# A change to a kernel

A Trainium2 kernel in raw Bass. Each change is traced through the code before it is run; then its result is given, and at the end why.

## The inputs

From the reference program:

~~~python
D_MODEL = 1024
BATCH = 1
SEQ = 1024
DEPTH = 1
CHUNK = 64
Q_BLOCK = 128
HEAD_DIM = 64
N_HEADS_A = 8
N_HEADS_B = 8
IDX_HEADS = 8
IDX_DIM = 64
TOPK_MAX = 256
ROPE_DIM = HEAD_DIM // 4
ROPE_THETA = 500000.0
N_GROUPS = 4
EXPERTS_PER_GROUP = 8
N_EXPERTS = N_GROUPS * EXPERTS_PER_GROUP
TOPK_IN_GROUP = 2
D_EXPERT = 512
EXPERT_BLOCK = 128
RMS_EPS = 1e-6
NEG_INF = -1e30
ATTN_SCALE = HEAD_DIM ** -0.5
IDX_SCALE = IDX_DIM ** -0.5
W_IN_SPLITS = (N_HEADS_A * HEAD_DIM, HEAD_DIM, HEAD_DIM, IDX_HEADS * IDX_DIM, IDX_DIM, IDX_HEADS,
               N_HEADS_B * HEAD_DIM, N_HEADS_B * HEAD_DIM, N_HEADS_B * HEAD_DIM, N_HEADS_B,
               D_MODEL, D_MODEL)
W_IN_COLS = sum(W_IN_SPLITS)
kernel_name = 'hybrid_dsa_fox_hiermoe_adaln_block'
_drawn_inputs = setup_inputs
def setup_inputs(seed: int = 0) -> dict:
    key = jax.random.key(seed)
    ks = jax.random.split(key, 24)
    L, D = DEPTH, D_MODEL
    def nrm(k, shape, scale):
        return jax.random.normal(k, shape, jnp.float32) * scale
    x = nrm(ks[0], (BATCH, SEQ, D), 1.0)
    c = nrm(ks[1], (BATCH, D), 1.0)
    start = jax.random.randint(ks[2], (BATCH, 1), 0, 64, dtype=jnp.int32) * CHUNK
    positions = (start + jnp.arange(SEQ, dtype=jnp.int32)[None, :]).astype(jnp.int32)
    return {
        'x': x,
        'c': c,
        'positions': positions,
        'w_mod': nrm(ks[3], (L, D, 6 * D), D ** -0.5),
        'b_mod': nrm(ks[4], (L, 6 * D), 0.02),
        'g_mix': 1.0 + nrm(ks[5], (L, D), 0.02),
        'w_in': nrm(ks[6], (L, D, W_IN_COLS), D ** -0.5),
        'b_forget': 2.0 + nrm(ks[7], (L, N_HEADS_B), 0.5),
        'w_out_a': nrm(ks[8], (L, N_HEADS_A * HEAD_DIM, D), (N_HEADS_A * HEAD_DIM) ** -0.5),
        'w_out_b': nrm(ks[9], (L, N_HEADS_B * HEAD_DIM, D), (N_HEADS_B * HEAD_DIM) ** -0.5),
        'w_out': nrm(ks[10], (L, D, D), D ** -0.5),
        'g_ffn': 1.0 + nrm(ks[11], (L, D), 0.02),
        'w_group': nrm(ks[12], (L, D, N_GROUPS), D ** -0.5),
        'b_group': nrm(ks[13], (L, N_GROUPS), 0.01),
        'w_router': nrm(ks[14], (L, D, N_EXPERTS), D ** -0.5),
        'b_router': nrm(ks[15], (L, N_EXPERTS), 0.01),
        'w_e_gate': nrm(ks[16], (L, N_EXPERTS, D, D_EXPERT), D ** -0.5),
        'w_e_up': nrm(ks[17], (L, N_EXPERTS, D, D_EXPERT), D ** -0.5),
        'w_e_down': nrm(ks[18], (L, N_EXPERTS, D_EXPERT, D), D_EXPERT ** -0.5),
        'g_final': 1.0 + nrm(ks[19], (D,), 0.02),
    }
def setup_inputs(seed=0):
    import zlib
    import numpy as np
    out = dict(_drawn_inputs(seed))
    spreads = {}
    factors = {'b_group': 6.754, 'b_router': 4.293, 'g_final': 2.839}
    for name, (base, spread) in spreads.items():
        noise = np.random.default_rng([zlib.crc32(name.encode()), seed]).standard_normal(out[name].shape)
        drawn = base * np.exp(spread * noise) if base else spread * noise
        out[name] = __import__('jax').numpy.asarray(drawn.astype(out[name].dtype))
    for name, factor in factors.items():
        out[name] = (out[name] * factor).astype(out[name].dtype)
    return out
~~~

## The kernel

This version passes the check below. Parts that the changes do not touch are left out, as marked.

~~~python
from contextlib import ExitStack
import numpy as np
import concourse.bass as bass
from concourse import mybir
F32 = mybir.dt.float32
F32R = mybir.dt.float32r
BF16 = mybir.dt.bfloat16
F16 = mybir.dt.float16
I32 = mybir.dt.int32
ALU = mybir.AluOpType
ACT = mybir.ActivationFunctionType
AX = mybir.AxisListType
ds = bass.ds
P = 128
D = 1024
S = 1024
KT = D // P
TT = S // P
HD = 64
NH = 8
PAIRS = NH // 2
# ... lines 22 to 32 left out
DQ = D // NT
# ... lines 34 to 44 left out
U = 1024
# ... lines 46 to 50 left out
NSB = TT - B0
WB = [(b + 1) * P for b in range(TT)]
MOFF = [P * b * (b + 1) // 2 for b in range(TT)]
MTOT = P * TT * (TT + 1) // 2
UNITS = [("b", p, b) for p in range(PAIRS) for b in range(TT - 1, -1, -1)]
UNITS += [("a", p, b) for p in range(PAIRS) for k in range(TT // 2) for b in (TT - 1 - k, k)]
N_B, N_U = PAIRS * TT, 2 * PAIRS * TT
TILES = [b for _, _, b in UNITS[N_B:N_B + TT]]
LEAD = 3
PJ_AT = {0: 0, 1: 1, 2: 2, 3: 3, 5: 4, 7: 5}
SCORE_PAIRS = (TT - TOPK // P) * NH // 2
PIECE_AFTER = [0, 0, 0, 0, 3, 5, 7, 9, 11, 13, 15, 17, 18, 20, 22, 23]
# ... lines 63 to 69 stand in the diff
GROUP_AT = [0]
TURN_AT = [0]
for _n in range(N_U):
    GROUP_AT.append(GROUP_AT[-1] + len(key_groups(_n)))
# ... lines 74 to 79 stand in the diff
    def up(self, ins, by=1):
        ins.then_inc(self.sem, by)
        self.n += by
        return self.now()
    def now(self):
        return self.n if self.i is None else self.i * self.per + self.n
    def enter(self, i, per):
        self.i, self.per, self.n0 = i, per, self.n
    def leave(self, rounds):
        assert self.n - self.n0 == self.per, (self.n - self.n0, self.per)
        self.n = self.n0 + self.per * rounds
        self.i = None
def build(nc, x, c, positions, w_mod, b_mod, g_mix, w_in, b_forget, w_out_a, w_out_b, w_out, g_ffn,
# ... lines 93 to 96 left out
    h2_d = nc.dram_tensor("h2_rows", (S, D), F32).ap()
    y_d = nc.dram_tensor("sum_rows", (S + P, D), F32).ap()
# ... lines 99 to 101 left out
    with ExitStack() as ctx:
# ... lines 103 to 106 left out
        ident = sb("ident", [P, P])
# ... lines 108 to 113 left out
        def at(u, n, shape=None):
            a = arena[:, int(u * U):int(u * U) + n]
            if shape is not None:
                names = " ".join(f"a{k}" for k in range(len(shape)))
                a = a.rearrange(f"p ({names}) -> p {names}", **{f"a{k}": s for k, s in enumerate(shape)})
            return a
        ps = ctx.enter_context(nc.psum_tensor("ps", [P, 8, 512], F32))
# ... lines 121 to 128 left out
        sil = sm(KT)
# ... lines 130 to 141 left out
        xs = at(37, 8 * U, [TT, D])
# ... lines 143 to 148 left out
        acc = [at(49, U), at(50, U)] + [at(45 + j, U) for j in range(4)]
# ... lines 150 to 178 left out
        vall = [at(u, U, [TT, P]) for u in (42, 12)]
        wB = [at(u, U, [KT, P]) for u in (15, 13, 41)]
        lg_b = [[at(u, U) for u in s] for s in ((30, 31), (32, 33), (34, 35), (36, 14))]
        lg_a = [[at(u, U) for u in s] for s in ((30, 31), (34, 34.5), (32, 33), (35, 35.5))]
        pT_b = [at(43 + j / 2, 512) for j in range(4)]
        pT_a = [at(u, 512) for u in (36, 36.5, 14, 14.5)]
        oT = [[at(u, U) for u in (25, 29, 24, 27)], [at(37 + p, U) for p in range(PAIRS)]]
        junk = [at(49 + j / 2, 512).bitcast(BF16) for j in range(2)]
        eqt, pre, selt = at(11, U), at(13, U), at(42, U)
        nmax = sm(16)
        wqa = [at(8 + k / 2, 512) for k in range(6)] + [at(50, 512), at(50.5, 512)]
# ... lines 190 to 196 stand in the diff
              for z in range(2)]
        eg = [at(34 + z, U) for z in range(2)]
        mT = at(16, 8 * U, [KT, S])
        wout = at(26, 8 * U, [KT, D])
        h_hi = [rounded[u][:] for u in (41, 42, 43, 44, 49, 50, 15, 36)]
        h_lo = [rounded[kt][:] for kt in range(KT)]
        w_hi = [[rounded[30 + 2 * z + g][:] for g in range(2)] for z in range(2)]
        w_lo = [[rounded[8 + 3 * z + g][:] for g in range(2)] for z in range(2)]
        x1 = at(0, 8 * U, [TT, D])
        ytmp = [at(42 + z, U) for z in range(2)]
        sqj = at(44, 512).bitcast(BF16)
# ... lines 208 to 247 left out
        w_dn = [at(u, 4 * U, [FE // P, D]) for u in (34, 38, 28)]
# ... lines 249 to 259 left out
        gfin = acc[2]
        bmb_in = sem("bmb_in")
        mbc_ps = sem("mbc_ps")
        mbc_ok = sem("mbc_ok")
# ... lines 264 to 327 left out
        pj_out = sem("pj_out")
# ... lines 329 to 334 left out
        pt_copied = sem("pt_copied")
# ... lines 336 to 339 left out
        qa_tm = sem("qa_tm")
        qa_rope = sem("qa_rope")
        qa_half = sem("qa_half")
        c_in = sem("c_in")
# ... lines 344 to 347 left out
        consts = sem("consts")
# ... lines 349 to 356 left out
        ssq_ok = sem("ssq_ok")
# ... lines 358 to 361 left out
        modp_ok = sem("modp_ok")
# ... lines 363 to 387 left out
        def logits(n):
            return (lg_b if n < N_B else lg_a)[n % 4]
        def pT_of(n, g):
            return (pT_b if n < N_B else pT_a)[g % 4]
        block = ctx.enter_context(nc.Block())
        @block.sync
        def _(sp):
            sp.dma_start(rows_c[0:KT, :], c.rearrange("o (t p) -> (o t) p", p=P)).then_inc(c_in, 16)
            for t in range(TT):
                sp.dma_start(xs[:, t, :], x_v[t]).then_inc(x_in[t], 16)
            sp.dma_start(rows_bg[0:16, :], b_mod[0, 0:2 * D].rearrange("(t p) -> t p", p=P)).then_inc(p_in, 16)
            sp.dma_start(rows_bg[16:24, :], g_mix[0].rearrange("(t p) -> t p", p=P)).then_inc(p_in, 16)
            sp.dma_start(rows_p[0:TT, :], positions[0].rearrange("(t p) -> t p", p=P)).then_inc(p_in, 16)
            sp.dma_start(bfb, b_forget[0:1, :].to_broadcast([P, NH])).then_inc(p_in, 16)
            for k in range(4):
                sp.dma_start(mod1[k], w_mod_v[:, k % 2 * 4:k % 2 * 4 + 4, k // 2 * D:(k // 2 + 1) * D]).then_inc(mod_in[k], 16)
            for k in range(2):
                kts = slice(4 * k, 4 * k + 4)
                sp.dma_start(wcat[:, kts, 0:W_F], w_in_v[:, kts, C_KA:C_KA + W_F]).then_inc(wi_in[k], 16)
            sp.dma_start(wcat[:, :, W_F:W_N], w_in_v[:, :, C_F:C_F + NH], allow_slow_non_contiguous=True).then_inc(bmb_in, 16)
            sp.dma_start(wB[0], w_in_v[:, :, C_QB:C_QB + P]).then_inc(wb_in[0], 16)
# ... lines 409 to 414 stand in the diff
            for j in range(1, 3):
                if j == 1:
                    sp.wait_ge(ip_ps, TT)
                else:
                    sp.wait_ge(acc_ok, 10)
                sp.dma_start(wB[j], w_in_v[:, :, (C_QB, C_KB, C_VB)[j]:(C_QB, C_KB, C_VB)[j] + P]).then_inc(wb_in[j], 16)
            for kt in range(0, KT, 2):
                sp.dma_start((at(8, 3 * U, [6, 512]) if kt < 6 else at(50, U, [2, 512]))[:, kt % 6:kt % 6 + 2, :],
                             w_in_v[:, kt:kt + 2, C_QA:C_QA + 512]).then_inc(wqa_in, 16)
            sp.wait_ge(cumt_sb, 1)
            sp.dma_start(cum_d, cumT[0:NH, :]).then_inc(cum_out, 16)
            sp.wait_ge(cum_out, 16)
            def bias_rows(p):
                for z in range(2):
                    sp.dma_start(bias[p % 2][z], cum_d[2 * p + z:2 * p + z + 1, :].to_broadcast([P, S])).then_inc(row_in[p % 2], 16)
# ... lines 430 to 432 left out
            sp.wait_ge(rel_ps, N_IU)
            bias_rows(0)
            bias_rows(1)
            for p in range(PAIRS - 1):
                for j in range(2):
                    sp.wait_ge(pj_ps, 6 * p + 2 * j + 2)
                    weights_b(p + 1, j)
                if p >= 1:
                    sp.wait_ge(lg_done, 2 * TT * p)
                    bias_rows(p + 1)
                sp.wait_ge(pj_ps, 6 * p + 6)
# ... lines 444 to 451 stand in the diff
                sp.dma_start(wO[z][1], w_in_v[:, :, ds(m * P + C_GB, P)]).then_inc(wo_in[z], 16)
                sp.dma_start(wO[z][2], w_out_a[0].rearrange("(t q) n -> q t n", q=P)[:, :, ds(m * P, P)]).then_inc(wo_in[z], 16)
                sp.dma_start(wO[z][3], w_out_b[0].rearrange("(t q) n -> q t n", q=P)[:, :, ds(m * P, P)]).then_inc(wo_in[z], 16)
            sp.wait_ge(mbc_ok, 9)
            for z in range(2):
                weights_o(z, z)
            with sp.Fori(0, KT // 2 - 1) as i:
                for z in range(2):
                    sp.wait_ge(yab_ps, 4 * i + 2 * z + 2)
                    sp.wait_ge(g_ps, 4 * i + 2 * z + 2)
                    weights_o(2 * i + 2 + z, z)
# ... lines 463 to 472 left out
            sp.dma_start(bgr[:, 0:NG], b_group[0:1, :].to_broadcast([P, NG])).then_inc(r_in, 16)
            sp.dma_start(bgr[:, NG:NG + NE], b_router[0:1, :].to_broadcast([P, NE])).then_inc(r_in, 16)
# ... lines 475 to 493 left out
            sp.dma_start(gfin, g_final.rearrange("(o n) -> o n", o=1).to_broadcast([P, D])).then_inc(gf_in, 16)
# ... lines 495 to 519 left out
        def _(pool):
            chain = Tally(pool_chain)
            def link(ins):
                pool.wait_ge(pool_chain, chain.up(ins))
            for j in range(HALF):
                pool.memset(invf[:, j:j + 1], float(np.float32(THETA) ** np.float32(-2 * j / ROPE))).then_inc(freq_ok, 1)
            for b in range(NSB):
                pool.memset(wm[:, b:b + 1], float(WB[B0 + b] - TOPK + 1)).then_inc(freq_ok, 1)
            pool.memset(ident[:], 0.0).then_inc(pool_chain, 1)
            pool.memset(upper[:], 1.0).then_inc(pool_chain, 1)
            pool.memset(ones[:], 1.0).then_inc(consts, 1)
            chain.n = 2
            pool.wait_ge(pool_chain, 2)
            pool.affine_select(out=ident[:], in_=ident[:], compare_op=ALU.not_equal, fill=1.0, base=0,
                               pattern=[[-1, P]], channel_multiplier=1).then_inc(consts, 1)
            pool.affine_select(out=upper[:], in_=upper[:], compare_op=ALU.is_ge, fill=0.0, base=0,
# ... lines 536 to 541 stand in the diff
                    pool.wait_ge(it_ps, t - 1)
                for j, col in enumerate((P_KI, P_KA)):
                    for z in range(2):
                        chain.up(pool.tensor_copy(ktm[t % 2][:, j, z * HD + ROPE:(z + 1) * HD],
                                                  kraw[t % 2][:, col + ROPE:col + HD]))
                chain.up(pool.tensor_copy(va[:, t, :], kraw[t % 2][:, P_VA:P_VA + HD]))
                chain.up(pool.tensor_scalar(wi[:, t, :], kraw[t % 2][:, P_WI:P_WI + NH], float(np.float32(NH ** -0.5)), None, ALU.mult))
                pool.wait_ge(pool_chain, chain.now())
                pool.tensor_tensor(fall[:, t, :], kraw[t % 2][:, P_F:P_F + NH], bfb, ALU.add).then_inc(k_spread, 1)
            pool.wait_ge(ip_ps, TT)
            link(pool.memset(sc[:, 0:MOFF[B0]], 0.0))
            for b in range(B0):
                pool.memset(sc[0:CHUNK, MOFF[b] + WB[b] - CHUNK:MOFF[b] + WB[b]], NEG).then_inc(win_ok, 1)
            for n in range(N_B):
# ... lines 556 to 617 left out
        def _(act):
            act.wait_ge(mrow_ps, 1)
            act.activation(sil, ps[:, 7, 16:16 + KT], ACT.Exp, scale=-1.0).then_inc(silu_e, 1)
            def square(t):
                act.wait_ge(x_in[t], 16)
                if t >= 2:
                    act.wait_ge(ssq_ok, t - 1)
                act.activation(sq_out[t % 2], xs[:, t, :], ACT.Square, accum_out=ssq[:, t:t + 1]).then_inc(ssq_ok, 1)
            def turned_x(t):
                act.wait_ge(xt_ps, 2 * t + 1)
                act.activation(hT[:, 0:4, t * P:(t + 1) * P], ps[:, 2 * t % 6, :].rearrange("p (j m) -> p j m", j=4), ACT.Copy).then_inc(xt_act, 1)
# ... lines 629 to 637 left out
            for i, bank in enumerate((6, 4)):
                act.wait_ge(mrow_ps, i + 3)
                act.activation(mrow[i][0:1, :], ps[0:1, bank, :], ACT.Copy).then_inc(mrow_ok, 1)
# ... lines 641 to 647 left out
            act.wait_ge(consts, 3)
            def project_out(t):
# ... lines 650 to 656 left out
                act.activation(kraw[t % 2][:, P_KI:P_KA], second[:, W_KI - 512:W_N - 512], ACT.Copy).then_inc(q_copied, 1)
                act.activation(kraw[t % 2][:, P_KA:P_N], first[:, W_KA:W_QI], ACT.Copy).then_inc(q_copied, 1)
                act.activation(q_rows[:, 0:512 - W_QI], first[:, W_QI:512], ACT.Copy).then_inc(q_copied, 1)
                act.activation(q_rows[:, 512 - W_QI:512], second[:, 0:W_KI - 512], ACT.Copy).then_inc(q_copied, 1)
            def turned_out(t):
                act.wait_ge(it_ps, t + 1)
                act.activation(qiT[:, :, t * P:(t + 1) * P], ps[:, 4 + t % 2, :].rearrange("p (j m) -> p j m", j=4),
                               ACT.Copy).then_inc(it_copied, 1)
                act.activation(kT[:, :, t * P:(t + 1) * P], ps[:, 6 + t % 2, 0:2 * P].rearrange("p (j m) -> p j m", j=2),
                               ACT.Copy).then_inc(it_copied, 1)
# ... lines 667 to 683 left out
            def pj_evac(p, g):
                act.wait_ge(pj_ps, 6 * p + g + 1)
                j, half = g // 2, g % 2
                if p == 0 and g == 4:
                    act.wait_ge(acc_ok, 10)
                if j < 2:
                    dst = raw[p % 2][j][:, half * 512:(half + 1) * 512]
                else:
                    dst = vall[p % 2][:, 4 * half:4 * half + 4, :].rearrange("q a n -> q (a n)")
                act.activation(dst, ps[:, 7, :], ACT.Copy, scale=float(HD ** -0.5) if j == 1 else 1.0).then_inc(pj_out, 1)
            def exps(n):
                b = UNITS[n][2]
                for z in range(2):
                    buf, u = logits(n)[z][:, 0:WB[b]], 2 * (n % TT) + z
                    act.wait_ge(lg_done, 2 * n + z + 1)
                    act.activation(buf, buf, ACT.Exp, bias=nmax[:, u:u + 1], scale=-1.0, accum_out=rs[:, u:u + 1]).then_inc(p_done, 1)
            def scaled(n, z):
                b = UNITS[n][2]
                buf, u = logits(n)[z][:, 0:WB[b]], 2 * (n % TT) + z
                act.wait_ge(r_ok, n + 1)
                act.activation(buf, buf, ACT.Copy, scale=rinv[:, u:u + 1]).then_inc(n_done, 1)
            def turned(n, f):
                g, k, keys = GROUP_AT[n] + f, TURN_AT[n] + f, key_groups(n)[f]
# ... lines 707 to 713 stand in the diff
                    act.wait_ge(t_done, qa_turn_at(i - 2) + 1)
                act.activation(atm[i % 2].rearrange("p h d -> p (h d)"), ps[:, 7, :], ACT.Copy).then_inc(qa_tm, 1)
            def qa_turned(i):
                k, t = qa_turn_at(i), TILES[i]
                act.wait_ge(t_done, k + 1)
                turned_q = ps[:, 4 + k % 2, :].rearrange("p (j m) -> p j m", j=4)
                act.activation(qaT[0][:, :, t * P:(t + 1) * P], turned_q[:, 0:2], ACT.Copy).then_inc(qa_half, 1)
                act.activation(qaT[1][:, :, t * P:(t + 1) * P], turned_q[:, 2:4], ACT.Copy).then_inc(pt_copied, 1)
            def high(kt):
                if kt == 0:
                    act.wait_ge(lg_done, 2 * (N_B + TT))
                if kt == KT - 1:
                    act.wait_ge(pv_done, GROUP_AT[N_U])
                act.activation(h_hi[kt], hT[:, kt, :], ACT.Copy).then_inc(hhi_ok, 1)
# ... lines 728 to 733 left out
            for n in range(-LEAD, N_U):
                if 1 <= n <= N_B:
                    _, p, b = UNITS[n - 1]
                    act.wait_ge(pv_done, GROUP_AT[n])
                    act.activation(oT[1][p][:, b * P:(b + 1) * P], ps[:, 6, 0:P], ACT.Copy).then_inc(o_done, 1)
                left = [0, 1] if 0 <= n + LEAD - 1 < N_B else []
                if n >= 0:
                    for f in range(len(key_groups(n))):
                        turned(n, f)
                        if left:
                            scaled(n + LEAD - 1, left.pop(0))
                for z in left:
                    scaled(n + LEAD - 1, z)
                if N_B - TT < n <= N_B:
                    qa_turned(n - (N_B - TT) - 1)
                if n + LEAD < N_U:
                    exps(n + LEAD)
                if -3 <= n < -1:
                    pj_evac(0, n + 7)
                elif 0 <= n < N_B - TT and n % TT in PJ_AT:
                    pj_evac(n // TT + 1, PJ_AT[n % TT])
                elif N_B - TT <= n < N_B:
                    qa_copy(n - (N_B - TT))
                if n >= N_U - TT and n - (N_U - TT) < KT - 1:
                    high(n - (N_U - TT))
            def high_w(slot, n_in):
                act.wait_ge(wo_in[slot], n_in)
                for g in range(2):
                    act.activation(w_hi[slot][g], wO[slot][g].rearrange("q t n -> q (t n)"), ACT.Copy).then_inc(whi_ok, 1)
            act.wait_ge(t_done, TURN_AT[N_U])
# ... lines 764 to 778 left out
            for t in range(TT + 1):
# ... lines 780 to 786 left out
                if t >= 1:
                    u = t - 1
                    for h in range(2):
# ... lines 790 to 792 left out
                        act.activation(h2T[u % 2][:, 4 * h:4 * h + 4, :].rearrange("q a n -> q (a n)"), ps[:, 4 + h, :], ACT.Copy).then_inc(h2t_ok, 1)
# ... lines 794 to 799 left out
            def xt_copy(b):
                act.wait_ge(rows_ps, b + 1)
                act.activation(xT.rearrange("q a n -> q (a n)"), ps[:, 0, 0:DQ], ACT.Copy).then_inc(xt_c, 1)
# ... lines 803 to 805 left out
            def hid_turned(b):
                act.wait_ge(ht_ps, b + 1)
                act.activation(hidT.rearrange("q a n -> q (a n)"), ps[:, 4, 0:FQ], ACT.Copy).then_inc(ht_ok, 1)
            def row_copy(q, n):
                act.wait_ge(xg_in[q], n)
                act.activation(xrow, xg[q], ACT.Copy).then_inc(xg_ok, 1)
# ... lines 812 to 836 left out
        def _(pe):
            pe.wait_ge(consts, 3)
            pe.wait_ge(c_in, 16)
            pe.transpose(ps[:, 7, 16:16 + KT], rows_c[0:KT, :], ident[0:KT, 0:KT]).then_inc(mrow_ps, 1)
            for t in range(TT):
                pe.wait_ge(xn_ok, t + 1)
                for h in range(2):
                    if t >= 3:
                        pe.wait_ge((xt_act, xt_dve)[h], t - 2)
                    for j in range(4):
                        kt = 4 * h + j
                        m = pe.transpose(ps[:, (2 * t + h) % 6, j * P:(j + 1) * P], xs[:, t, kt * P:(kt + 1) * P], ident[:])
                    m.then_inc(xt_ps, 1)
            pe.wait_ge(sil_ok, 2)
            pe.transpose(ps[:, 7, 32:56], rows_bg[0:24, :], ident[0:24, 0:24])
            pe.transpose(ps[:, 7, 56:56 + TT], rows_f[0:TT, :], ident[0:TT, 0:TT]).then_inc(mrow_ps, 1)
            for i, bank in enumerate((6, 4)):
                if i == 1:
                    pe.wait_ge(xt_act, TT)
                for kt in range(KT):
                    if kt % 4 == 0:
                        pe.wait_ge(mod_in[2 * i + kt // 4], 16)
                    m = pe.matmul(ps[0:1, bank, :], sil[:, kt:kt + 1], mod1[2 * i + kt // 4][:, kt % 4, 0:512], start=kt == 0, stop=kt == KT - 1)
                m.then_inc(mrow_ps, 1)
                for h in range(2):
                    pe.wait_ge((acc_ok, mrow_ok)[h], i + 1)
                    for k in range(8 * i + 4 * (1 - h), 8 * i + 4 * (1 - h) + 4):
                        if h == 0:
                            m = pe.matmul(ps[:, 7, k:k + 1], acc[i][:, (k % KT) * P:(k % KT + 1) * P], ones[:, 0:1], start=True, stop=True)
                        else:
                            m = pe.matmul(ps[:, 7, k:k + 1], mrow[i][0:1, k % 4 * P:(k % 4 + 1) * P], ones[0:1, 0:1], start=True, stop=True)
            m.then_inc(modp_ok, 1)
            def project(t):
                if t >= 2:
                    pe.wait_ge(q_copied, 4 * (t - 1))
                for kt in range(KT):
                    if t == 0 and kt % 3 == 0:
                        pe.wait_ge(xt_act, TT + 1 + kt // 3)
                    elif t == 0:
# ... lines 876 to 880 left out
                if t == 0:
                    pe.wait_ge(bmb_in, 16)
# ... lines 883 to 886 left out
            def turn(t):
# ... lines 888 to 893 left out
                for j in range(4):
                    pe.transpose(ps[:, 4 + t % 2, j * P:(j + 1) * P], q[:, j * P:(j + 1) * P], ident[:])
                for j in range(2):
                    m = pe.transpose(ps[:, 6 + t % 2, j * P:(j + 1) * P], ktm[t % 2][:, j, :], ident[:])
# ... lines 898 to 904 left out
            def index_scores(n):
# ... lines 906 to 909 left out
                for a in range(0, w, 512):
                    e = min(a + 512, w)
                    for z in range(2):
                        half = slice(z * HD, (z + 1) * HD)
                        m = pe.matmul(ps[:, 2 * ((n + z) % 3) + a // 512, 0:e - a], qiT[half, h // 2, blk * P:(blk + 1) * P],
                                      kT[half, 0, a:e], start=True, stop=True)
                        if e == w:
                            m.then_inc(rel_ps, 1)
            def piece(g, part):
                j, half = g // 2, g % 2
                if part == 0:
# ... lines 921 to 924 left out
                    pe.wait_ge(pj_out, g)
                for kt in range(2 * part, 2 * part + 2):
                    m = pe.matmul(ps[:, 7, :], wB[j][:, kt, :], hT[:, kt, half * 512:(half + 1) * 512],
# ... lines 928 to 930 left out
            for k in range(SCORE_PAIRS):
# ... lines 932 to 939 left out
                if k == 1:
                    pe.wait_ge(cum_sb, 1)
                    pe.wait_ge(pj_out, 1)
                    for t in range(TT):
                        m = pe.transpose(ps[0:NH, 6 + t // 4, (t % 4) * P:(t % 4 + 1) * P], cum[:, t, :], ident[:])
                    m.then_inc(cumt_ps, 1)
            def pj_group(p, g):
                j, half = g // 2, g % 2
                if g % 2 == 0:
                    pe.wait_ge(wb_in[j], 16 * (p + 1))
                pe.wait_ge(pj_out, 6 * p + g)
                if j < 2:
                    for kt in range(KT):
                        m = pe.matmul(ps[:, 7, :], wB[j][:, kt, :], hT[:, kt, half * 512:(half + 1) * 512],
                                      start=kt == 0, stop=kt == KT - 1)
                else:
                    for a in range(4):
                        t = 4 * half + a
# ... lines 958 to 961 left out
            def scores(n):
                kind, p, b = UNITS[n]
                if kind == "b":
                    q, k = raw[p % 2]
                    if n % TT == 0:
                        pe.wait_ge(pj_out, 6 * p + 4)
                else:
                    q, k = qaT[p // 2][:, p % 2, :], kT[:, 1, :]
                    if n < N_B + TT:
                        pe.wait_ge(pt_copied, qa_turn_at(n - N_B) + 1)
                pe.wait_ge(lg_done, 2 * n)
                for a in range(0, WB[b], 512):
                    e = min(a + 512, WB[b])
                    for z in range(2):
                        half = slice(z * HD, (z + 1) * HD)
                        m = pe.matmul(ps[:, 2 * z + a // 512, 0:e - a], q[half, b * P:(b + 1) * P], k[half, a:e], start=True, stop=True)
                m.then_inc(qk_done, 1)
            def turn_p(n, f):
                k, keys = TURN_AT[n] + f, key_groups(n)[f]
# ... lines 981 to 990 stand in the diff
                g, k, keys = GROUP_AT[n] + f, TURN_AT[n] + f, key_groups(n)[f]
                pe.wait_ge(pt_copied, k + 1)
                if f == 0:
                    pe.wait_ge(o_done, n)
                    if kind == "b" and n % TT == 0:
                        pe.wait_ge(pj_out, 6 * p + 6)
                for i, kb in enumerate(keys):
                    for z in range(2):
                        v = vall[p % 2][:, kb, z * HD:(z + 1) * HD] if kind == "b" else va[:, kb, :]
                        m = pe.matmul(ps[z * HD:(z + 1) * HD, 6, 0:P], v, pT_of(n, g)[:, (2 * i + z) * P:(2 * i + z + 1) * P],
                                      start=kb == 0, stop=kb == b)
                m.then_inc(pv_done, 1)
            pe.wait_ge(relu_ok, N_IU)
            def qa_tile(i):
# ... lines 1005 to 1013 stand in the diff
            def qa_turn(i):
                k = qa_turn_at(i)
                pe.wait_ge(qa_rope, i + 1)
                pe.wait_ge(pt_copied, k - 1)
                for j in range(4):
                    m = pe.transpose(ps[:, 4 + k % 2, j * P:(j + 1) * P], atm[i % 2].rearrange("p h d -> p (h d)")[:, j * P:(j + 1) * P], ident[:])
                m.then_inc(t_done, 1)
# ... lines 1021 to 1034 stand in the diff
                        values(n, f - 1)
                if N_B - TT < n <= N_B:
                    qa_turn(n - (N_B - TT) - 1)
                if -3 <= n < -1:
                    pj_group(0, n + 7)
                elif 0 <= n < N_B - TT and n % TT in PJ_AT:
# ... lines 1041 to 1050 stand in the diff
                for z in range(4):
                    slot, half = z // 2, z % 2
                    w = wO[slot]
                    if half == 0:
                        pe.wait_ge(wo_in[slot], 64 * i + 64)
                    pe.wait_ge(mg_done, 4 * i + z + 1)
                    tok = slice(half * 512, (half + 1) * 512)
                    for g in range(2):
                        for kt in range(4):
                            m = pe.matmul(ps[:, 4 * half + 2 + g, :], w[2 + g][:, kt, :], oT[g][kt][:, tok], start=kt == 0, stop=kt == 3)
                    m.then_inc(yab_ps, 1)
                    if half == 0:
                        pe.wait_ge(wlo_ok, 4 * i + z + 2)
                    pe.wait_ge(hlo_ok, KT)
                    for g in range(2):
                        for kt in range(KT):
                            rows = slice(kt * P, (kt + 1) * P)
                            w_h, h_h = w_hi[slot][g][:, rows], h_hi[kt][:, tok]
                            for k, (a, b) in enumerate(((w_h, h_h), (w_h, h_lo[kt][:, tok]), (w_lo[slot][g][:, rows], h_h))):
                                m = pe.matmul(ps[:, 4 * half + g, :], a, b,
                                              start=kt == 0 and k == 0, stop=kt == KT - 1 and k == 2)
                    m.then_inc(g_ps, 1)
            def h2_turned(u):
                for h in range(2):
# ... lines 1075 to 1077 left out
                    for j in range(4):
                        kt = 4 * h + j
                        m = pe.transpose(ps[:, 4 + h, j * P:(j + 1) * P], h2[u % 2][:, kt * P:(kt + 1) * P], ident[:])
# ... lines 1081 to 1126 left out
            def rows_turned(b):
                pe.wait_ge(xg_ok, b + 1)
                rows_t = xrow.rearrange("r (p t) -> r t p", t=NX)
                for t in range(NX):
                    m = pe.transpose(ps[:, 0, t * P:(t + 1) * P], rows_t[:, t, :], ident[:])
# ... lines 1132 to 1139 left out
            def hidden_turned(b):
                pe.wait_ge(hid_ok, b + 1)
                hid_t = hid.rearrange("r (p t) -> r t p", t=NH_T)
                for t in range(NH_T):
                    m = pe.transpose(ps[:, 4, t * P:(t + 1) * P], hid_t[:, t, :], ident[:])
# ... lines 1145 to 1192 left out
            last = NE - 1
            expert(last, last % SETS, last // SETS, ((last - 1) % SETS, 16 * ((last - 1) // SETS) + 16))
            used = pe.value_load(n_used[0:1, :], min_val=1, max_val=BLOCKS)
            hidden_turned(used - 1)
            down(used - 1, last % SETS, 16 * (last // SETS) + 16)
        @block.vector
        def _(dve):
            chain = Tally(dve_chain)
            def link(ins):
                dve.wait_ge(dve_chain, chain.up(ins))
            def mod_sums(n):
# ... lines 1204 to 1211 stand in the diff
                m.then_inc(acc_ok, 1)
            def first_sums(h):
                a = acc[h][:, 512:1024]
                for t in range(KT):
                    w = mod1[2 * h + t // 4][:, t % 4, 512:1024]
                    if t % 4 == 0:
                        dve.wait_ge(mod_in[2 * h + t // 4], 16)
                    if t == 0:
                        link(dve.tensor_scalar(a, w, sil[:, 0:1], None, ALU.mult))
                        continue
                    m = dve.scalar_tensor_tensor(a, w, sil[:, t:t + 1], a, ALU.mult, ALU.add)
# ... lines 1223 to 1228 left out
            def mean(t):
                dve.wait_ge(ssq_ok, t + 1)
                dve.tensor_scalar(ssq[:, t:t + 1], ssq[:, t:t + 1], 1.0 / D, EPS, ALU.mult, ALU.add).then_inc(ms_ok, 1)
            dve.wait_ge(mrow_ps, 1)
            dve.wait_ge(silu_e, 1)
            link(dve.tensor_scalar(sil, sil, 1.0, None, ALU.add))
            link(dve.reciprocal(sil, sil))
            dve.tensor_tensor(sil, sil, ps[:, 7, 16:16 + KT], ALU.mult).then_inc(sil_ok, 1)
# ... lines 1237 to 1254 left out
            dve.wait_ge(modp_ok, 1)
# ... lines 1256 to 1283 left out
            for t in range(TT):
# ... lines 1285 to 1292 left out
                chain.up(dve.tensor_tensor(tq[:, 0], q, cs.to_broadcast([P, NH, ROPE]), ALU.mult))
                chain.up(dve.tensor_tensor(tq[:, 1], q, sn.to_broadcast([P, NH, ROPE]), ALU.mult))
                chain.up(dve.tensor_tensor(tk[:, 0], k, cs.to_broadcast([P, 2, ROPE]), ALU.mult))
                link(dve.tensor_tensor(tk[:, 1], k, sn.to_broadcast([P, 2, ROPE]), ALU.mult))
# ... lines 1297 to 1364 left out
            def bit_set():
                link(dve.tensor_tensor(cand.bitcast(I32), thr_bits.bitcast(I32), bitt.bitcast(I32).to_broadcast([P, NSB]), ALU.bitwise_or))
# ... lines 1367 to 1375 left out
            room = {n: 5 + UNITS[n][2] / 2 + 8 * (n % TT in PJ_AT or n >= N_B - TT) - UNITS[n + LEAD][2] / 3 if n >= 0 else 13 for n in SEARCH_STEPS}
            parts, k, at_cost, at_room = {}, 0, 0, 0
            for n in SEARCH_STEPS:
                at_room += room[n]
                while k < len(cost) and (at_cost + cost[k] / 2) * sum(room.values()) <= at_room * sum(cost):
                    at_cost += cost[k]
                    parts.setdefault(n, []).append(search[k % len(search)])
# ... lines 1383 to 1385 left out
            def largest(n):
# ... lines 1387 to 1389 left out
                if n >= 4:
                    dve.wait_ge(t_done, TURN_AT[n - 2 if n == N_B + 1 else n - 3])
                for z in range(2):
# ... lines 1393 to 1398 left out
                    dve.tensor_tensor_reduce(logits(n)[z][:, 0:w], ps[:, 2 * z:2 * z + 2, :].rearrange("p a n -> p (a n)")[:, 0:w],
# ... lines 1400 to 1405 left out
            def scaled(n):
                b = UNITS[n][2]
                dve.wait_ge(r_ok, n + 1)
                for z in range(2):
                    buf, u = logits(n)[z][:, 0:WB[b]], 2 * (n % TT) + z
                    dve.tensor_scalar(buf, buf, rinv[:, u:u + 1], None, ALU.mult).then_inc(n_done, 1)
            def out_a(n):
                _, p, b = UNITS[n]
                dve.wait_ge(pv_done, GROUP_AT[n + 1])
                dve.tensor_copy(oT[0][p][:, b * P:(b + 1) * P], ps[:, 6, 0:P]).then_inc(o_done, 1)
# ... lines 1416 to 1431 left out
            def rope_a(i):
                t, at_q = TILES[i], atm[i % 2]
                dve.wait_ge(qa_tm, i + 1)
                tq = art[i % 2]
                q = at_q[:, :, 0:ROPE]
                cs = cos2[:, t].rearrange("p a b -> p (a b)").unsqueeze(1)
                sn = sin2[:, t].rearrange("p a b -> p (a b)").unsqueeze(1)
                chain.up(dve.tensor_tensor(tq[:, 0], q, cs.to_broadcast([P, NH, ROPE]), ALU.mult))
                link(dve.tensor_tensor(tq[:, 1], q, sn.to_broadcast([P, NH, ROPE]), ALU.mult))
                chain.up(dve.tensor_tensor(at_q[:, :, 0:HALF], tq[:, 0, :, 0:HALF], tq[:, 1, :, HALF:ROPE], ALU.add))
                dve.tensor_tensor(at_q[:, :, HALF:ROPE], tq[:, 0, :, HALF:ROPE], tq[:, 1, :, 0:HALF], ALU.add).then_inc(qa_rope, 1)
            parts[-LEAD] = [count_first, signs_out]
            parts.setdefault(27, []).extend([signs_back, count_above])
# ... lines 1445 to 1456 stand in the diff
                dve.wait_ge(hhi_ok, kt + 1)
                dve.tensor_tensor(h_lo[kt], hT[:, kt, :], h_hi[kt].bitcast(F32), ALU.subtract).then_inc(hlo_ok, 1)
            def low_w(slot, n):
                for g in range(2):
# ... lines 1461 to 1473 stand in the diff
                if N_B <= n + LEAD - 1 < N_U:
                    inverse(n + LEAD - 1)
# ... lines 1476 to 1481 stand in the diff
                if n + LEAD < N_B:
                    inverse(n + LEAD)
                for piece in todo[half:]:
                    piece()
            out_a(N_U - 1)
            low_w(0, 0)
            low(KT - 1)
            dve.wait_ge(dve_chain, chain.now())
            dve.sem_inc(mg_done, 2)
            def merge(i, more):
                for z in range(4):
                    dve.wait_ge(g_exp, 4 * i + z + 1)
# ... lines 1494 to 1516 left out
            for t in range(TT):
# ... lines 1518 to 1528 left out
                dve.tensor_scalar(ssq[:, t:t + 1], ssq[:, t:t + 1], 1.0 / D, EPS, ALU.mult, ALU.add).then_inc(ms2_ok, 1)
# ... lines 1530 to 1547 left out
            def first_of_max(vals, n, top, key, iota, onehot):
                link(dve.tensor_reduce(top, vals, AX.X, ALU.max))
                link(dve.tensor_tensor(key, vals, top.unsqueeze(2).to_broadcast([P, TT, n]), ALU.is_equal))
                link(dve.scalar_tensor_tensor(key, key, -2.0 * n, iota.unsqueeze(1).to_broadcast([P, TT, n]), ALU.mult, ALU.add))
                link(dve.tensor_reduce(kmin, key, AX.X, ALU.min))
                link(dve.tensor_tensor(onehot, key, kmin.unsqueeze(2).to_broadcast([P, TT, n]), ALU.is_equal))
# ... lines 1554 to 1557 left out
            dve.tensor_tensor(ex4, grp, gmx.unsqueeze(2).to_broadcast([P, TT, NG]), ALU.subtract).then_inc(g_sub, 1)
            em4 = em.rearrange("q t (e g) -> q t g e", g=NG)
            link(dve.tensor_tensor(em4, exl.rearrange("q t (g e) -> q t g e", g=NG),
                                   oh4.unsqueeze(3).to_broadcast([P, TT, NG, EPG]), ALU.mult))
# ... lines 1562 to 1566 left out
            for k in range(2):
                chain.up(dve.tensor_tensor(ohe[k].rearrange("q t (e g) -> q t g e", g=NG), oh4.unsqueeze(3).to_broadcast([P, TT, NG, EPG]),
                                           oh8[k].unsqueeze(2).to_broadcast([P, TT, NG, EPG]), ALU.mult))
# ... lines 1570 to 1588 left out
            link(dve.tensor_tensor(em, ps[:, 0, 0:TT * NE].rearrange("q (e t) -> q t e", t=TT), pst.unsqueeze(1).to_broadcast([P, TT, NE]), ALU.add))
# ... lines 1590 to 1598 left out
            def one_hot(out, iota, index, n, items):
                return dve.tensor_tensor(out, iota.unsqueeze(1).to_broadcast([P, items, n]),
                                         index.unsqueeze(2).to_broadcast([P, items, n]), ALU.is_equal)
            def over_blocks(out, what):
                return dve.tensor_tensor(out, owned, what.unsqueeze(2).to_broadcast([P, 2 * TT, ROWS]), ALU.mult)
            link(one_hot(owned, ib, slot_b, ROWS, 2 * TT))
            chain.up(over_blocks(named, tokf.rearrange("q k t -> q (k t)")))
            for k in range(2):
                half = slice(k * TT, (k + 1) * TT)
                m = one_hot(in_slot[:, half, :], iq, slot_q[:, half], P, TT)
# ... lines 1609 to 1673 left out
            for t in range(TT):
                dve.wait_ge(f_sq, t + 1)
                dve.tensor_scalar(ssq[:, t:t + 1], ssq[:, t:t + 1], 1.0 / D, EPS, ALU.mult, ALU.add).then_inc(f_ms, 1)
# ... lines 1677 to 1680 left out
_INS = ['x', 'c', 'positions', 'w_mod', 'b_mod', 'g_mix', 'w_in', 'b_forget', 'w_out_a', 'w_out_b', 'w_out', 'g_ffn',
        'w_group', 'b_group', 'w_router', 'b_router', 'w_e_gate', 'w_e_up', 'w_e_down', 'g_final']
_OUTS = [((1, S, D), 'float32')]
def kernel(**inputs):
# ... lines 1685 to 1690 left out
    for name in _INS:
        a = _np.ascontiguousarray(inputs[name])
        arrays[f"in_{name}_dram"] = a
        args.append(nc.dram_tensor(f"in_{name}_dram", a.shape, _mybir.dt.from_np(a.dtype), kind="ExternalInput").ap())
    for i, (shape, dtype) in enumerate(_OUTS):
        dt = _mybir.dt.from_np(_np.dtype(dtype))
        args.append(nc.dram_tensor(f"out_{i}_dram", shape, dt, kind="ExternalOutput").ap())
# ... lines 1698 to 1701 left out
~~~

## The check

Each version is built for the chip and then run in the instruction-level simulator with its race detector on. The run must end, and the outputs must be finite and agree with the reference within bounds. A version can fail by a data race, a semaphore race, a deadlock, NaN or inf, wrong values, a read of memory that it has not written, or a refusal by the build. The simulator fills memory that was never written with NaN and refuses most reads of bytes that still belong to an earlier tile.

## Change 1, to the kernel above

~~~diff
--- before.py
+++ after.py
@@ -63,7 +63,8 @@
 BITS = 31
 SEARCH_STEPS = range(-1, 27)
 CHOOSE_AT = {28: 7, 29: 6, 30: 5, 31: 2, 32: 4, 33: 3}
-MOD_AT = N_B + TT + 4
+MOD_AT = N_B - TT
+A2_AT = N_B + TT + 4
 def key_groups(n):
     b = UNITS[n][2]
     return [range(k, min(k + 2, b + 1)) for k in range(0, b + 1, 2)]
@@ -74,6 +75,13 @@
     TURN_AT.append(TURN_AT[-1] + len(key_groups(_n)) + (N_B - TT < _n <= N_B))
 def qa_turn_at(i):
     return TURN_AT[N_B - TT + 2 + i] - 1
+FIRST_OF_THREE = N_B + 1
+def turn_bank(k):
+    k -= TURN_AT[FIRST_OF_THREE]
+    return (7, 4 + TURN_AT[FIRST_OF_THREE] % 2, 5 - TURN_AT[FIRST_OF_THREE] % 2)[k % 3] if k >= 0 else 4 + (k + TURN_AT[FIRST_OF_THREE]) % 2
+def copied_before(k):
+    since = k - TURN_AT[FIRST_OF_THREE]
+    return k - 1 if since < 0 else k - 2 if since else 0
 class Tally:
     def __init__(self, sem):
         self.sem, self.n, self.i, self.per, self.n0 = sem, 0, None, 0, 0
@@ -190,7 +198,6 @@
         atm = [at(41 + z / 2, 512, [NH, HD]) for z in range(2)]
         art = [at(15.5 + z / 4, 256, [2, NH, ROPE]) for z in range(2)]
         qaT = [at(u, 2 * U, [2, S]) for u in (21, 27)]
-        bmb = at(8, 4 * U, [4, D])
         gffn = at(12, U)
         gt1, sh2, a2, gt2 = acc[2:6]
         wO = [[at(8 + 3 * z, U, [KT, P]), at(9 + 3 * z, U, [KT, P]), at(10 + 3 * z, 512, [4, P]), at(10.5 + 3 * z, 512, [4, P])]
@@ -409,6 +416,9 @@
             sp.wait_ge(xt_ps, 16)
             sp.wait_ge(modp_ok, 1)
             for n in range(4, 12):
+                if n == 6:
+                    sp.wait_ge(consts, 4)
+                    sp.dma_start(at(45, 4 * U)[0:1, :], b_mod[0:1, 2 * D:6 * D]).then_inc(bmb_in, 16)
                 if n >= 6:
                     sp.wait_ge(acc_ok, n - 3)
                 sp.dma_start(mod2[n % 2], w_mod_v[:, :, n * 512:(n + 1) * 512]).then_inc(mod_in[n % 2], 16)
@@ -444,8 +454,6 @@
                 weights_b(p + 1, 2)
             sp.wait_ge(lg_done, 2 * (N_B + TT))
             sp.wait_ge(qa_ps, TT)
-            for q in range(4):
-                sp.dma_start(bmb[:, q, :], b_mod[0:1, (2 + q) * D:(3 + q) * D].to_broadcast([P, D])).then_inc(bmb_in, 16)
             sp.dma_start(gffn, g_ffn[0:1, :].to_broadcast([P, D])).then_inc(bmb_in, 16)
             def weights_o(m, z):
                 sp.dma_start(wO[z][0], w_in_v[:, :, ds(m * P + C_GA, P)]).then_inc(wo_in[z], 16)
@@ -536,6 +544,9 @@
                                pattern=[[1, P]], channel_multiplier=-1).then_inc(consts, 1)
             pool.wait_ge(p_in, 64)
             pool.wait_ge(consts, 3)
+            pool.wait_ge(ssq_ok, TT)
+            pool.wait_ge(modp_ok, 1)
+            pool.memset(at(45, 4 * U), 0.0).then_inc(consts, 1)
             for t in range(TT):
                 pool.wait_ge(q_copied, 4 * t + 2)
                 if t >= 2:
@@ -707,7 +718,7 @@
                 act.wait_ge(t_done, k + 1)
                 if g >= 4:
                     act.wait_ge(pv_done, g - 3)
-                act.activation(pT_of(n, g)[:, 0:2 * len(keys) * P], ps[:, 4 + k % 2, 0:2 * len(keys) * P], ACT.Copy).then_inc(pt_copied, 1)
+                act.activation(pT_of(n, g)[:, 0:2 * len(keys) * P], ps[:, turn_bank(k), 0:2 * len(keys) * P], ACT.Copy).then_inc(pt_copied, 1)
             def qa_copy(i):
                 act.wait_ge(qa_ps, i + 1)
                 if i >= 2:
@@ -981,10 +992,10 @@
                 if f == 0:
                     pe.wait_ge(n_done, 2 * n + 2)
                 if k >= 2:
-                    pe.wait_ge(pt_copied, k - 1)
+                    pe.wait_ge(pt_copied, copied_before(k))
                 for i, kb in enumerate(keys):
                     for z in range(2):
-                        m = pe.transpose(ps[:, 4 + k % 2, (2 * i + z) * P:(2 * i + z + 1) * P], logits(n)[z][:, kb * P:(kb + 1) * P], ident[:])
+                        m = pe.transpose(ps[:, turn_bank(k), (2 * i + z) * P:(2 * i + z + 1) * P], logits(n)[z][:, kb * P:(kb + 1) * P], ident[:])
                 m.then_inc(t_done, 1)
             def values(n, f):
                 kind, p, b = UNITS[n]
@@ -1005,9 +1016,7 @@
                 t = TILES[i]
                 if i == 0:
                     pe.wait_ge(wqa_in, 64)
-                    pe.wait_ge(pj_out, 6 * PAIRS)
-                else:
-                    pe.wait_ge(qa_tm, i)
+                pe.wait_ge(mbc_ok, i + 1)
                 for kt in range(KT):
                     m = pe.matmul(ps[:, 7, :], hT[:, kt, t * P:(t + 1) * P], wqa[kt], start=kt == 0, stop=kt == KT - 1)
                 m.then_inc(qa_ps, 1)
@@ -1021,14 +1030,15 @@
             def modulate(n):
                 if n == 0:
                     pe.wait_ge(acc_ok, 10)
-                    pe.wait_ge(qa_tm, TT)
+                    pe.wait_ge(pj_out, 6 * PAIRS)
                 else:
-                    pe.wait_ge(mbc_ok, n)
+                    pe.wait_ge(qa_tm, n)
                 pe.matmul(ps[:, 7, :], ones[:], acc[2 + n // 2][:, (n % 2) * 512:(n % 2 + 1) * 512], start=True, stop=True).then_inc(mbc_ps, 1)
-            for n in range(-LEAD, N_U):
-                if n + LEAD < N_U:
-                    scores(n + LEAD)
+            for n in range(-LEAD, FIRST_OF_THREE):
+                scores(n + LEAD)
                 groups = len(key_groups(n)) if n >= 0 else 0
+                if MOD_AT <= n < MOD_AT + 8:
+                    modulate(n - MOD_AT)
                 for f in range(groups):
                     turn_p(n, f)
                     if f >= 1:
@@ -1041,10 +1051,21 @@
                     pj_group(n // TT + 1, PJ_AT[n % TT])
                 elif N_B - TT <= n < N_B:
                     qa_tile(n - (N_B - TT))
-                elif MOD_AT <= n < MOD_AT + 8:
-                    modulate(n - MOD_AT)
                 if groups:
                     values(n, groups - 1)
+            for n in range(FIRST_OF_THREE, N_U):
+                if n + LEAD < N_U:
+                    scores(n + LEAD)
+                if n > FIRST_OF_THREE:
+                    values(n - 1, len(key_groups(n - 1)) - 1)
+                groups = len(key_groups(n))
+                for f in range(groups):
+                    turn_p(n, f)
+                    if f >= 2:
+                        values(n, f - 2)
+                if groups >= 2:
+                    values(n, groups - 2)
+            values(N_U - 1, len(key_groups(N_U - 1)) - 1)
             pe.wait_ge(mbc_ok, 9)
             pe.wait_ge(o_done, N_U)
             with pe.Fori(0, KT // 2) as i:
@@ -1204,8 +1225,9 @@
                 w = mod2[n % 2]
                 dve.wait_ge(mod_in[n % 2], 16 * ((n - 4) // 2 + 2))
                 a = acc[n // 2][:, (n % 2) * 512:(n % 2 + 1) * 512]
-                link(dve.tensor_scalar(a, w[:, 0, :], sil[:, 0:1], None, ALU.mult))
-                for t in range(1, KT):
+                if n == 4:
+                    dve.wait_ge(bmb_in, 32)
+                for t in range(KT):
                     m = dve.scalar_tensor_tensor(a, w[:, t, :], sil[:, t:t + 1], a, ALU.mult, ALU.add)
                     if t < KT - 1:
                         link(m)
@@ -1445,12 +1467,11 @@
             for n, b in CHOOSE_AT.items():
                 parts.setdefault(n, []).append(lambda b=b: choose(b - B0))
             def modulate(n):
-                if n == 0:
-                    dve.wait_ge(bmb_in, 96)
                 half = slice((n % 2) * 512, (n % 2 + 1) * 512)
                 dve.wait_ge(mbc_ps, n + 1)
-                dve.tensor_tensor(acc[2 + n // 2][:, half], ps[:, 7, :], bmb[:, n // 2, half], ALU.add).then_inc(mbc_ok, 1)
+                dve.tensor_copy(acc[2 + n // 2][:, half], ps[:, 7, :]).then_inc(mbc_ok, 1)
             def modulate_a2():
+                dve.wait_ge(bmb_in, 48)
                 dve.wait_ge(mbc_ok, 8)
                 dve.scalar_tensor_tensor(a2, a2, 1.0, gffn, ALU.add, ALU.mult).then_inc(mbc_ok, 1)
             def low(kt):
@@ -1461,13 +1482,13 @@
                     dve.wait_ge(whi_ok, n + g + 1)
                     dve.tensor_tensor(w_lo[slot][g], wO[slot][g].rearrange("q t n -> q (t n)"), w_hi[slot][g].bitcast(F32), ALU.subtract).then_inc(wlo_ok, 1)
             for n in range(MOD_AT, MOD_AT + 8):
-                parts.setdefault(n, []).append(lambda n=n: modulate(n - MOD_AT))
-            parts[MOD_AT + 7].append(modulate_a2)
+                parts.setdefault(n, []).insert(0, lambda n=n: modulate(n - MOD_AT))
+            parts.setdefault(A2_AT, []).append(modulate_a2)
             for n in range(N_U - TT + 1, N_U):
                 parts.setdefault(n, []).append(lambda n=n: low(n - (N_U - TT) - 1))
             for n in range(-LEAD, N_U):
                 todo = parts.get(n, [])
-                if n > N_B:
+                if N_B < n <= FIRST_OF_THREE:
                     out_a(n - 1)
                 if N_B - TT < n <= N_B:
                     rope_a(n - (N_B - TT) - 1)
@@ -1476,6 +1497,8 @@
                     scaled(n + LEAD - 1)
                 if n + LEAD < N_U:
                     largest(n + LEAD)
+                if n > FIRST_OF_THREE:
+                    out_a(n - 1)
                 half = len(todo) // 2 if n + LEAD < N_B else 0
                 for piece in todo[:half]:
                     piece()
~~~

### Trace

1. The hunks in order:
- Constants: `MOD_AT` 44 → 24; `A2_AT` = 44.
- `FIRST_OF_THREE` = 33, `turn_bank`, `copied_before`: PSUM banks 4, 5, 7 and `pt_copied` thresholds.
- `bmb` (units 8-11) removed.
- SP: at `n == 6` wait `consts` 4, then load a 4·D bias row to partition 0 of units 45-48 on `bmb_in`; the four late `bmb` loads go.
- Pool: waits on `ssq_ok`, `modp_ok`, then a memset of units 45-48, `consts` +1.
- ACT `turned` and PE `turn_p`: bank and wait changes.
- `qa_tile` waits `mbc_ok`; PE `modulate` waits `pj_out`, then `qa_tm`.
- PE loop split at 33, with `values` lagging by two groups.
- `mod_sums` accumulates onto the seed and waits `bmb_in` 32.
- DVE `modulate` is a copy; `modulate_a2` waits `bmb_in` 48; `out_a` moves behind `largest` for n > 33.

2. Turn numbers. Groups per pair are 4+4+3+3+2+2+1+1 = 20. `TURN_AT[24]` = 60, `TURN_AT[25]` = 64, then the extra turn for n = 25..32 gives 69, 73, 77, 80, 83, 85, 87, 92. So `TURN_AT[33]` = 92 and `GROUP_AT[33]` = 84. `turn_bank`: k = 90 → 4, 91 → 5, 92 → 7, 93 → 4, 94 → 5, 95 → 7. The last `qa_turn` has k = 91, bank 5, and matches ACT's `4 + k % 2`.

3. Is each bank copied out before reuse? k = 93 reuses bank 4 of k = 90 and waits `pt_copied` 91, which covers it. k = 94 reuses bank 5 of 91 and waits 92. k = 95 reuses bank 7 of 92 and waits 93. k = 92 waits 0, so bank 7 must be free otherwise: its last user is `qa_tile(7)`, copied by `qa_copy(7)` → `qa_tm` 8 → `rope_a(7)` → `qa_rope` 8, and PE at n = 32 runs `pe.wait_ge(qa_rope, i + 1)` with i = 7. Closed.

4. Bank 7 in n = 24..31. `modulate(0)` waits `pj_out` 24, the last evacuation (ACT n = 23). DVE copies, `mbc_ok` 1; `qa_tile(0)` waits 1; `qa_copy(0)` gives `qa_tm` 1; `modulate(1)` waits 1. At i = 7, `qa_tile` waits 8. All accesses alternate with waits. Can this lock? DVE's `modulate(i)` follows at most `inverse(n+2)`, which needs ACT's `exps(n+2)`, which needs turns and `qa_turn` of PE iteration n-1; those precede `qa_tile` in PE order. `modulate(i)` on PE needs `qa_copy(i-1)` of ACT iteration n-1, whose inputs come from iteration n-1. No cycle.

5. Split PE loop. n = 33 (b = 0, one group): turn only. n = 34 (four groups): `values(33,0)`, turns 0, 1, 2, values 0, turn 3, values 1, then values 2; n = 35 issues values 3. Three groups: 0, 1, then 2 in the next pass; two: 0, then 1; the last is issued after the loop. Every value group occurs once, in order. ACT's copy g waits `pv_done` g-3, meaning values g-4; the lag never exceeds that. Closed.

6. `out_a` order. For n = 34, DVE runs `largest(37)`, needing `scores(37)`, issued first in PE iteration 34; `out_a(33)` then needs `values(33,0)`, next on PE. That value waits `o_done` 33, from `out_a(32)` at DVE n = 33, before. A later `values(n,0)` waits `out_a(n-1)`, whose predecessors are all earlier on PE. No cycle. After the loop `pe.wait_ge(o_done, N_U)` frees banks 4-7 for the gates.

7. Seeded sums. Partition 0 of acc[2..5] starts as the bias and the others as 0; the ones matmul sums partitions, so the bias enters once. `at(45, 4 * U)` equals acc[2..5] contiguously. Link count: seven links before and after. Later the copy overwrites acc only after `mbc_ps`. Values are right. The memset orders before the row load through `consts` 4, and the row load before the sums through `bmb_in` 32. Earlier holders of units 45-48 are in lines left out; the waits on `ssq_ok` 8 and `modp_ok` cover the squares and the `mrow` readers.

8. Does `bmb_in` still identify the load that a wait wants? First increment: `sp.dma_start(wcat[:, :, W_F:W_N], ...).then_inc(bmb_in, 16)`. Its consumer is PE in `project(0)`: `if t == 0: pe.wait_ge(bmb_in, 16)`. Second increment, new: the bias row, also 16. If the second can be in flight before the first has completed, 16 no longer names the wcat load.
SP's waits before the second are `xt_ps` 16, `modp_ok` 1, `consts` 4. `modp_ok` is PE's increment, issued before `project`. `consts` 4 is Pool's memset, after `p_in` 64, `consts` 3, `ssq_ok` 8, `modp_ok` 1. None needs the wcat load or PE's wait. SP's `acc_ok` 3 wait at n = 6 stands after the new load.

9. Could queue order save it? Both issue from SP, but the Trainium skill's DMA page states that completion is not FIFO per issuing engine, and that with two DMAs in flight on one semaphore a wait for the first can pass on the second's engine increments; it asks for one semaphore per in-flight slot. The wcat load is 8 columns per row, flagged `allow_slow_non_contiguous`, thus many short runs; the bias row is one partition. Before the change the next `bmb_in` load followed `lg_done` 80, far behind PE's wait, so 16 was unambiguous. After it, PE's wait at 16 can be met by a mixture or by the bias row alone, with the forget columns still unread from DRAM.

10. Other semaphores. `wait_ge(consts, 3)` stays sound: the fourth increment is issued after Pool itself waited 3. `bmb_in` 48: gffn is issued after `lg_done` 80, behind the DVE wait for 32. `mbc_ok` 9 still equals eight copies plus a2. `mod_in` reuse is guarded by `acc_ok`. Unit 12 (gffn, wO[1][1]) is read by a2 before `mbc_ok` 9 lets SP load wO.

11. Weighing. Bank rotation, lag and bias arithmetic hold. What remains is the wait at `bmb_in` 16, which two unordered DMAs can satisfy on printed lines. It is structural, whatever the actual timing, and met early in the run, in `project(0)`. The resulting early read of wcat would be the data side of the same fault. The remaining doubt is whether the detector credits same-queue DMA order. Forecast: a semaphore race on `bmb_in`.

Verdict before the run: it fails with a semaphore race (chance of passing: 17 in 100).

### Result

The version failed with a semaphore race.

~~~text
SemaphoreRace: PE (I-3202) waits for semaphore $100 bmb_in >= 16, which can be met by SP (I-71) (incremented it to 16) and also by SP (I-78) (incremented it to 32): on hardware the wait may pass after either.
~~~

## Trying a fix

Step 8 found this fault. SP's I-71 is the `W_F:W_N` load, raising `bmb_in` to 16, and I-78 is the bias row, raising it to 32. PE's I-3202 is the wait for 16 in `project(0)`. A repair can order the second increment after the first one or after that wait; an SP wait does so without another semaphore.

~~~diff
--- before.py
+++ after.py
@@ -419,4 +419,5 @@
                 if n == 6:
                     sp.wait_ge(consts, 4)
+                    sp.wait_ge(bmb_in, 16)
                     sp.dma_start(at(45, 4 * U)[0:1, :], b_mod[0:1, 2 * D:6 * D]).then_inc(bmb_in, 16)
                 if n >= 6:
~~~

With the wait, the bias row is issued only after the forget columns have landed in full, so 16 can come from I-71 alone. The load waited for is already issued and depends on no later work, so no cycle arises; the counts 32 and 48 stay. The `gffn` load remains behind DVE's wait for 32. The risk is a hidden fault: earlier users of units 45-48 in left-out lines, or the new bank rotation. Chance of passing: 80 in 100.

The patched version passed the check.

The run confirms that the SP wait removes the reported race and that no further fault hid behind it in the simulator; the patched version was not run on a chip. The patch cures the fault: the bias row's increment now follows the forget columns' completion. It gives up the overlap of those columns' load with the bias row. A separate semaphore for the bias row would mend it too, with DVE's waits for 32 and 48 changed to fit.

## Why change 1 failed

The deciding rule is in the Trainium skill's DMA page: with two DMAs in flight on one semaphore, a wait for the first can pass on the second's engine increments, as DMA completion is not FIFO per issuing engine. Before the change, SP issued the next load on this semaphore only after waits that PE feeds later than `project(0)`, so its increments were ordered after PE's wait. A chip could read stale forget weights.

The trace in hindsight. The forecast was right. Steps 8 and 9 decided it. The result settles the doubt left in step 11 for this wait: the detector gives no credit here for the two DMAs' increments sharing the SP queue. Step 7 rested on left-out lines for the earlier holders of units 45 to 48. The bank rotation, the lagged values, the order of `out_a` and the seeded sums of steps 2 to 7 all stand in the patched version, which passed; no run tested any of them alone.

To carry over. When a DMA is added or moved earlier and posts on a semaphore that another load already uses, check that its issue is ordered after every wait meant for the earlier load alone, or after that load's completion, through a chain of waits and not through the queue.
